# A change to a kernel

A Trainium2 kernel in raw Bass. Each change is traced through the code before it is run; then its result is given, and at the end why.

## The inputs

From the reference program:

~~~python
D_MODEL = 1024
BATCH = 1
SEQ = 256
DEPTH = 2
CHUNK = 64
Q_BLOCK = 128
EPS = 1e-6
A_HEADS = 4
A_QK_DIM = 32
A_V_DIM = 64
B_HEADS = 6
B_DIM = 64
CONV_WIDTH = 4
C_HEADS = 6
C_Q_LORA = 192
C_KV_LORA = 128
C_NOPE = 64
C_ROPE = 32
C_V_DIM = 64
ROPE_THETA = 10000.0
D_MIX = A_HEADS * A_V_DIM + B_HEADS * B_DIM + C_HEADS * C_V_DIM
IN_SIZES = (A_HEADS * A_QK_DIM, A_HEADS * A_QK_DIM, A_HEADS * A_QK_DIM, A_HEADS * A_QK_DIM, A_HEADS * A_V_DIM,
            B_HEADS * B_DIM, B_HEADS * B_DIM, B_HEADS * B_DIM, B_HEADS * B_DIM, B_HEADS, B_HEADS,
            C_Q_LORA, C_KV_LORA, C_ROPE)
IN_WIDTH = sum(IN_SIZES)
D_FF = 3584
N_EXPERTS = 8
TOP_K = 2
EXPERT_BLOCK = 256
kernel_name = "hybrid_hymba_diff_mlstm_mla_moe_block"
~~~

The reference program's inputs, by name, type and shape:

~~~text
x: float32 [1, 256, 1024]
c: float32 [1, 1024]
positions: int32 [1, 256]
w_ada: float32 [2, 2, 1024, 3072]
b_ada: float32 [2, 2, 3072]
g_norm: float32 [2, 4, 1024]
w_in: float32 [2, 1024, 2668]
w_out: float32 [2, 1024, 1024]
lam_q1: float32 [2, 32]
lam_k1: float32 [2, 32]
lam_q2: float32 [2, 32]
lam_k2: float32 [2, 32]
g_diff: float32 [2, 64]
w_conv: float32 [2, 4, 768]
b_conv: float32 [2, 768]
b_igate: float32 [2, 6]
b_fgate: float32 [2, 6]
g_mlstm: float32 [2, 384]
g_q_lat: float32 [2, 192]
g_kv_lat: float32 [2, 128]
w_uq: float32 [2, 192, 576]
w_ukv: float32 [2, 128, 768]
w_gate_d: float32 [1, 1024, 3584]
w_up_d: float32 [1, 1024, 3584]
w_down_d: float32 [1, 3584, 1024]
w_router: float32 [1, 1024, 8]
b_router: float32 [1, 8]
w_gate_e: float32 [1, 8, 1024, 3584]
w_up_e: float32 [1, 8, 1024, 3584]
w_down_e: float32 [1, 8, 3584, 1024]
~~~

## The kernel

This version passes the check below. Parts that the changes do not touch are left out, as marked.

~~~python
from contextlib import ExitStack
import numpy as np
import concourse.bass as bass
from concourse import mybir
F32 = mybir.dt.float32
F32R = mybir.dt.float32r
I32 = mybir.dt.int32
U32 = mybir.dt.uint32
ALU = mybir.AluOpType
ACT = mybir.ActivationFunctionType
AX = mybir.AxisListType
P = 128
T, D, L = 256, 1024, 2
TB = T // P
KD = D // P
CHUNK, EPS = 64, 1e-6
AH, AQ, AV = 4, 32, 64
BH, BD, CW = 6, 64, 4
CH, CQL, CKV, CN, CR, CV = 6, 192, 128, 64, 32, 64
FF, NE = 3584, 8
# ... lines 21 to 26 left out
ARENA = 23808
SLOTS, SW = 7, 256
FT = FF // P
STAGES = FT // 2
EARLY = SLOTS - D // SW
USES = 3 * STAGES
SPLITS = 5
# ... lines 34 to 39 stand in the diff
TWO_PI = 2.0 * np.pi
PI_1 = 6.28125
PI_2 = float(np.float32(np.floor((TWO_PI - PI_1) * 2 ** 22) / 2 ** 22))
PI_3 = float(np.float32(TWO_PI - PI_1 - PI_2))
PI_LOW = 3.1415925
def const_table():
    t = np.zeros((P, C_END), np.float32)
# ... lines 47 to 61 left out
def weight_uses():
# ... lines 63 to 67 left out
    def mixer(l):
# ... lines 69 to 94 left out
def pack_weights(inputs):
# ... lines 96 to 99 left out
    parts = []
# ... lines 101 to 182 left out
def build(nc, ap, out, ypairs):
# ... lines 184 to 187 left out
    expert_at = {u: i for i, u in enumerate(expert_list)}
# ... lines 189 to 195 left out
    with ExitStack() as ctx:
        def sb(name, shape, dt=F32):
            return ctx.enter_context(nc.sbuf_tensor(name, shape, dt))
        def ps(name, shape):
            return ctx.enter_context(nc.psum_tensor(name, shape, F32))
        def sem(name):
            return ctx.enter_context(nc.semaphore(name))
        Y = ps("Y", [P, 4, 512])
        PG = ps("PG", [P, 2, 512])
        TRB = ps("TRB", [P, 2, 512])
        pj = [Y[:, 0, :], Y[:, 1, :]]
        sc = [Y[:, 2, :], Y[:, 3, :], PG[:, 0, :], PG[:, 1, :]]
        tr = [TRB[:, 0, :], TRB[:, 1, :]]
        Yf = Y[:, :, :].rearrange("p b c -> p (b c)")
        Yk = Yf.rearrange("p (k t) -> p k t", k=KD)
        with nc.sbuf_tensor("ring_parts", [P, SLOTS, KD * SW], F32R) as ring_parts:
            pass
        ring = sb("ring", [P, SLOTS, KD, SW])
        xT = sb("xT", [P, KD, T])
        hT = sb("hT", [P, KD, T])
        with nc.sbuf_tensor("scr_parts", [P, KD * T], F32R) as scr_parts:
            pass
        scr = sb("scr", [P, KD, T])
        with nc.sbuf_tensor("h_parts", [P, 2, KD, T], F32R) as h_parts:
# ... lines 220 to 232 stand in the diff
        root_ = sb("root_", [P, TB])
        diag = sb("diag", [P, TB, P])
        mod = sb("mod", [P, 2 * L, 24])
        gs = sb("gs", [P, 2 * L, KD])
        gg = sb("gg", [P, 2 * L, KD])
# ... lines 238 to 242 left out
        gdr = sb("gdr", [P, L])
        gd = sb("gd", [P, L])
        bg = sb("bg", [BH, L, 2])
        rbias = sb("rbias", [P, NE])
        wr = sb("wr", [P, KD, 32])
# ... lines 248 to 259 stand in the diff
        rden = sb("rden", [P, 12])
        aK = sb("aK", [P, 12])
        em = sb("em", [P, 12])
        nm = sb("nm", [P, 14, 2])
        se = sb("se", [P, 14, 2])
        rc = sb("rc", [P, 14, 2])
        with nc.sbuf_tensor("parts", [P, ARENA], F32R) as parts:
            pass
        arena = sb("arena", [P, ARENA])
        cnt = sb("cnt", [P, NE], I32)
# ... lines 270 to 281 stand in the diff
            if len(dims) == 3:
                a = a.rearrange("p (a b c) -> p a b c", a=dims[0], b=dims[1])
            return a
        wuq = cut("mixer", 2, CH * (CN + CR))
        wukv = cut("mixer", CH * (CN + CV))
        qkA = cut("mixer", 4, T)
        va = cut("mixer", TB, AH * AV)
# ... lines 289 to 315 left out
        sg = cut("dense", 2, T)
        act_parts = parts[:, 0:4 * T].rearrange("p (a b t) -> p a b t", a=2, b=2)
        act_hi, act_lo = act_parts[:, 0, :, :], act_parts[:, 1, :, :]
        w_parts = [parts[:, 4 * T + i * KD * SW:4 * T + (i + 1) * KD * SW] for i in range(2 * SPLITS)]
        w_hi, w_lo = w_parts[:SPLITS], w_parts[SPLITS:]
        h_hi, h_lo = h_parts[:, 0, :, :], h_parts[:, 1, :, :]
        def cut_parts(user, *dims):
# ... lines 323 to 355 stand in the diff
        y1 = scr.rearrange("p k t -> p (k t)").rearrange("p (b d) -> p b d", b=TB)
        y2 = tok
        ring_at = top["ffn"]
        ring_e = [ring[:, (n_before + i) % SLOTS, :, :] for i in range(SLOTS)] + [cut("ffn", KD, SW) for _ in range(SLOTS_E - SLOTS)]
# ... lines 360 to 366 stand in the diff
        iota = con[:, C_IOTA:C_IOTA + PAIRS]
        strip_sum = con[:, C_SEL:C_SEL + NE]
        gn = pcol[:, 0, 0:64].rearrange("p (l s k) -> p l s k", l=L, s=4)
        wc = pcol[:, 0, 64:112].rearrange("p (l j i) -> p l j i", l=L, j=CW)
        bc = pcol[:, 0, 112:124].rearrange("p (l i) -> p l i", l=L)
# ... lines 372 to 398 left out
        landed_e = [sem(f"landed_e{i}") for i in range(SLOTS_E)]
# ... lines 400 to 444 left out
        gu_full = sem("gu_full")
        silu_done = sem("silu_done")
        act_ready = sem("act_ready")
        down_done = sem("down_done")
# ... lines 449 to 458 left out
        xe_ready = sem("xe_ready")
# ... lines 460 to 464 left out
        y_summed = sem("y_summed")
        ysq_ready = sem("ysq_ready")
        msq_ready = sem("msq_ready")
        end_rstd = sem("end_rstd")
        conv_hi = sem("conv_hi")
# ... lines 470 to 479 stand in the diff
        xg_banks = [PG[:, 0, :], PG[:, 1, :], Y[:, 0, :], Y[:, 1, :], Y[:, 2, :], Y[:, 3, :]] + tr
        xtok_banks = [[PG[:, 0, :], PG[:, 1, :]], tr]
        KINDS = ("gate", "up", "down")
        def dense_use(kind, s):
# ... lines 484 to 525 left out
        def blocks(n):
            return [(j, min(P, n - j * P)) for j in range((n + P - 1) // P)]
        def gate_up_of(m, u):
            w = SW if m > 32 else P
            if m == P:
                return PG[:, u % 2, 0:w], PG[:, u % 2, w:2 * w], slice(0, P), w
            return PG[0:P // 2, u % 2, 0:w], PG[P // 2:P, u % 2, 0:w], slice(P // 2, P), w
        def turned_of(m, u):
            bank = tr[u % 2]
            if m == 32:
                return bank[:, P // 2:P].rearrange("p (f t) -> p f t", f=2)
            return bank[:, 0:2 * P].rearrange("p (f t) -> p f t", f=2)[:, :, P - m:P]
        def units(n):
            bl = blocks(n)
            return [(s * len(bl) + j, s, j, m) for s in range(STAGES) for j, m in bl]
        def outputs(j, m):
            if m == P:
                return [(Y[:, 2 * j + h, :], h * 512, 512) for h in range(2)]
            n = P // m
            w = D // n
            return [(Y[i * m:(i + 1) * m, 2 * j + 2 * i // n, 0:w], i * w, w) for i in range(n)]
        def at_unit(e, n, u):
            return e * FT + (FT + (u + 1) * (2 // len(blocks(n))))
        def at_own(e, n, u):
            return e * FT + (u + 1) * (2 // len(blocks(n)))
        def turns(n):
            bl = [(j, m) for j, m in blocks(n)]
            return [(i, j, m) for i, (j, m) in enumerate(sorted(bl, key=lambda x: x[1]))]
# ... lines 554 to 563 left out
        def _(sp):
# ... lines 565 to 573 left out
            for u, (kind, a, b) in enumerate(uses):
# ... lines 575 to 577 left out
                slot = ring[:, slot_of[u], :, :]
                if n < KD * SW:
                    slot = slot[:, :, 0:n // KD]
                else:
                    slot = slot.rearrange("p k c -> p (k c)")
# ... lines 583 to 587 left out
            def expert_use(i, e):
                slot = ring_e[i % SLOTS_E].rearrange("p k c -> p (k c)")
# ... lines 590 to 613 left out
        def _(pe):
# ... lines 615 to 679 left out
            def split_product(out_, w, x, c, first, last):
# ... lines 681 to 683 left out
                return mm(out_, w_lo[w][:, c], x[0], start=False, stop=last,
                          skip_group_check=True)
# ... lines 686 to 703 left out
            def mixer(l):
                def slot(name, c):
# ... lines 706 to 888 left out
                for h in range(BH):
                    bank = take_sc((("w", h), l))
                    sel = ident[0:BH, h:h + 1].to_broadcast([BH, P])
# ... lines 892 to 894 left out
                    mm(bank[:, T:T + P], ident, caus, start=False, stop=True,
                       skip_group_check=True).then_inc(sc_full, 1)
# ... lines 897 to 1014 left out
            mm(bank[:, 2 * NE:3 * NE], ones[:, :], Mm[:, 1, :], start=False, stop=True).then_inc(tr_full, 1)
# ... lines 1016 to 1028 left out
            pe.sem_inc(ye_ready, 2)
            def landed_unit(e, *unit):
                i = expert_at[unit]
                pe.wait_ge(landed_e[i % SLOTS_E], e * (16 * USES // SLOTS_E) + 16 * (i // SLOTS_E + 1))
                return ring_e[i % SLOTS_E].rearrange("p k c -> p (k c)")
            def turn(e, n, u, m):
                pe.wait_ge(act_ready, at_unit(e, n, u))
                if u >= 2:
                    pe.wait_ge(at_ready, at_own(e, n, u - 2))
                r, width = gate_up_of(m, u)[2:]
# ... lines 1039 to 1041 left out
                last.then_inc(tp_full, 2 // len(blocks(n)))
            def expert_whole(e, n):
                def gate_up(s):
                    w = [landed_unit(e, "gu", s, h).rearrange("p (k c) -> p k c", k=KD // 2) for h in range(2)]
                    if s >= 2:
                        pe.wait_ge(act_ready, at_unit(e, n, s - 2))
                    bank = PG[:, s % 2, :]
                    width = gate_up_of(n, s)[3]
# ... lines 1050 to 1053 left out
                    last.then_inc(gu_full, 2)
                def down(s):
                    w = landed_unit(e, "down", s).rearrange("p (f c) -> p f c", f=2)
                    pe.wait_ge(at_ready, at_own(e, n, s))
                    if s == 0:
                        pe.wait_ge(ye_ready, e * 2 + 2)
                    for f in range(2):
                        for o, c, width in outputs(0, n):
                            last = mm(o, actT[:, s % 2, f, 0:n], w[:, f, c:c + width],
                                      start=(s == 0 and f == 0), stop=(s == STAGES - 1 and f == 1))
                    last.then_inc(down_done, 2)
                for i in range(STAGES + 2):
                    if i < STAGES:
                        gate_up(i)
                    if 1 <= i <= STAGES:
                        turn(e, n, i - 1, n)
# ... lines 1070 to 1098 stand in the diff
                                      start=(opens and k == 0), stop=(closes and k == KD // 2 - 1))
# ... lines 1100 to 1109 stand in the diff
                        if u >= 2:
# ... lines 1111 to 1139 stand in the diff
                                last = mm(o, a[:, u % 2, f, :], w[:, f, c:c + width],
                                          start=(opens and s == 0 and f == 0), stop=(closes and s == STAGES - 1 and f == 1))
# ... lines 1142 to 1182 stand in the diff
                    last = nc.tensor.transpose(xtok_banks[b][k // 4][:, (k % 4) * P:(k % 4 + 1) * P],
                                               xT[:, k, b * P:(b + 1) * P], ident)
            last.then_inc(end_full, 1)
            pe.wait_ge(ye_ready, 2 * NE + 2)
            pe.wait_ge(diag8_ready, KD)
# ... lines 1188 to 1191 left out
        def _(act_e):
            ae = act_e
            def run(out_, in_, func, **kw):
                return nc.scalar.activation(out_, in_, func, **kw)
# ... lines 1196 to 1199 left out
            def squares_pre(n):
                for j in range(4):
# ... lines 1202 to 1205 left out
                    run(scr[:, 2 * j:2 * j + 2, :], xT[:, 2 * j:2 * j + 2, :], ACT.Square).then_inc(sq_ready, 1)
            def shift(n):
                for k in range(KD):
                    ae.wait_ge(hx_ready, KD * n + k + 1)
                    run(hT[:, k, :], hT[:, k, :], ACT.Identity, bias=mod[:, n, k:k + 1]).then_inc(h_ready, 1)
            def squares_post(n, ready, value):
                ae.wait_ge(ready, value)
                for j in range(4):
                    run(scr[:, 2 * j:2 * j + 2, :], Yk[:, 2 * j:2 * j + 2, :], ACT.Square).then_inc(sq_ready, 1)
            def ada_rows(third):
# ... lines 1216 to 1219 left out
                run(arow[:, ROW_SLOT[third], :], tr[TR.bank(name)][:, 0:SW], ACT.Copy).then_inc(tr_free[TR.bank(name)], 1)
            def mixer(l):
# ... lines 1222 to 1347 left out
            run(cos[CN:CN + CR, :], cos[CN:CN + CR, :], ACT.Sin).then_inc(rope_set, 1)
# ... lines 1349 to 1353 left out
            def split(d):
# ... lines 1355 to 1358 left out
                run(w_hi[d % SPLITS], ring[:, slot_of[u], :, :].rearrange("p k c -> p (k c)"),
                    ACT.Copy).then_inc(split_hi, 1)
            for i in range(2):
                k = slice(i * KD // 2, (i + 1) * KD // 2)
                ae.wait_ge(h_ready, KD + (i + 1) * KD // 2)
                run(h_hi[:, k, :], hT[:, k, :], ACT.Copy).then_inc(h_hi_ready, 1)
            for d in range(3):
                split(d)
            for t in range(FT):
                ae.wait_ge(gu_full, t + 1)
                if t >= 2:
                    ae.wait_ge(act_ready, t - 1)
                run(sg[:, t % 2, :], PG[:, t % 2, 0:T], ACT.Silu).then_inc(silu_done, 1)
# ... lines 1372 to 1386 left out
            run(gt2[:, :, 1], gt2[:, :, 0], ACT.Exp).then_inc(gap_exp, 1)
            ae.wait_ge(y_full, 4)
            for q in range(4):
                run(htok_hi[:, q // 2, (q % 2) * 512:(q % 2 + 1) * 512], Y[:, q, :], ACT.Copy).then_inc(htok_ready, 1)
            for k in range(0, KD, 2):
                ae.wait_ge(xg_full, k + 1)
                run(xs[:, k * PAIRS:(k + 1) * PAIRS], xg_banks[k], ACT.Copy).then_inc(xs_ready, 1)
            for b in range(TB):
                ae.sem_inc(y_stored[b], 16)
            ae.wait_ge(table_ready, 1)
            ae.wait_ge(xs_ready, KD)
            def silu(e, n, u, m):
                gate, up, r, width = gate_up_of(m, u)
                ae.wait_ge(gu_full, at_unit(e, n, u))
                if u >= 2:
                    ae.wait_ge(act_ready, at_unit(e, n, u - 2))
                run(sgK[r, u % 2, 0:width], gate, ACT.Silu).then_inc(silu_done, 2 // len(blocks(n)))
            def weights_hi(e, q):
                ae.wait_ge(landed_e[q % SLOTS_E], e * (16 * USES // SLOTS_E) + 16 * (q // SLOTS_E + 1))
                if q >= HI:
                    ae.wait_ge(hi_used, e * USES + (q - HI + 1))
                    ae.wait_ge(conv_lo, e * USES + (q - HI + 1))
                run(w_hi_e[q % HI], ring_e[q % SLOTS_E].rearrange("p k c -> p (k c)"), ACT.Copy).then_inc(conv_hi, 1)
            def turned_hi(e, n, u, m):
# ... lines 1411 to 1447 stand in the diff
                for j, m in blocks(n):
                    for piece, c, width in outputs(j, m):
                        if c < D // 2:
                            last = run(yeK[0:m, j, c:c + width], piece, ACT.Copy)
                last.then_inc(ye_ready, 1)
                ae.wait_ge(ye_ready, e * 2 + 4)
                start = ae.value_load(first[0:1, bass.ds(e, 1)], min_val=0, max_val=PAIRS)
                for j, m in blocks(n):
                    ae.dma_start(ypairs[bass.ds(start + j * P, m), :], yeK[0:m, j, :]).then_inc(y_stored[j], 16)
                if len(blocks(n)) == 1:
                    ae.sem_inc(y_stored[1], 16)
            experts(ae, "act", expert)
            for b in range(TB):
                ae.wait_ge(y_back[b], 32)
                run(y1[:, b, :], y1[:, b, :], ACT.Copy, scale=gt2[:, b, 0:1]).then_inc(y1_scaled, 1)
            for b in range(TB):
                ae.wait_ge(y_summed, b + 1)
                run(mixT[:, 4 * b:4 * b + 4, :].rearrange("p k t -> p (k t)"), y2[:, b, :], ACT.Square,
                    accum_out=msq[:, b:b + 1]).then_inc(ysq_ready, 1)
        @block.vector
        def _(ve):
# ... lines 1469 to 1483 left out
            def mean(kind, n):
                bank, free = tr_item(kind, n, "partial")
                V.tensor_copy(s4[:, :], bank[:, 0:T]).then_inc(free, 1)
                bank, free = tr_item(kind, n, "total")
                V.tensor_scalar(meps[:, :], bank[:, 0:TB], 1.0 / (32 * D), EPS, ALU.mult, ALU.add).then_inc(free, 1)
                ve.wait_ge(rstd_ready, RS[(kind, n)] + 1)
                for b in range(TB):
# ... lines 1491 to 1497 stand in the diff
                if n:
                    mean("pre", n)
# ... lines 1500 to 1512 stand in the diff
                    V.tensor_tensor(xT[:, k, :], xT[:, k, :], scr[:, k, :], ALU.add).then_inc(x_updv, 1)
            def ada(third):
                if third is None:
                    return
# ... lines 1517 to 1520 left out
                V.tensor_tensor(mod[:, n, m].rearrange("p (c j) -> p j c", j=2), cols,
                                bada[:, n, m].rearrange("p (c j) -> p j c", j=2), ALU.add).then_inc(free, 1)
# ... lines 1523 to 1529 left out
            def mixer(l):
# ... lines 1531 to 1565 left out
                V.tensor_scalar(ms[:, MS[("c", l)], 0:4], ss[:, :], EPS, None, ALU.add).then_inc(mean_ready, 1)
# ... lines 1567 to 1820 left out
            for q in range(4):
                o = slice((q % 2) * 512, (q % 2 + 1) * 512)
                ve.wait_ge(htok_ready, q + 1)
                V.tensor_tensor(htok_lo[:, q // 2, o], Y[:, q, :], htok_hi[:, q // 2, o].bitcast(F32),
                                ALU.subtract).then_inc(hlo_ready, 1)
# ... lines 1826 to 1846 left out
            for b in range(TB):
                V.scalar_tensor_tensor(sel[:, b, :], iota, slot[:, 2 * b + 1:2 * b + 2], sel[:, b, :].bitcast(F32),
                                       ALU.is_equal, ALU.add).then_inc(sel_ready, 1)
# ... lines 1850 to 1852 left out
            ve.sem_inc(table_ready, 1)
# ... lines 1854 to 1860 left out
            for k in range(1, KD, 2):
                ve.wait_ge(xg_full, k + 1)
                V.tensor_copy(xs[:, k * PAIRS:(k + 1) * PAIRS], xg_banks[k]).then_inc(xs_ready, 1)
            def gated(e, n, u, m):
                gate, up, r, width = gate_up_of(m, u)
                ve.wait_ge(silu_done, at_unit(e, n, u))
                V.tensor_tensor(actK[r, u % 2, 0:width], up, sgK[r, u % 2, 0:width],
                                ALU.mult).then_inc(act_ready, 2 // len(blocks(n)))
            def weights_lo(e, q):
                ve.wait_ge(conv_hi, e * USES + q + 1)
                V.tensor_tensor(w_lo_e[q % SLOTS_E], ring_e[q % SLOTS_E].rearrange("p k c -> p (k c)"),
                                w_hi_e[q % HI].bitcast(F32), ALU.subtract).then_inc(conv_lo, 1)
            def turned_lo(e, n, u, m):
                ve.wait_ge(athi_ready, at_own(e, n, u))
                if u >= 2:
                    ve.wait_ge(down_done, at_unit(e, n, u - 2))
                V.tensor_tensor(at_lo[:, u % 2, :, 0:m], turned_of(m, u), at_hi[:, u % 2, :, 0:m].bitcast(F32),
                                ALU.subtract).then_inc(at_ready, 2 // len(blocks(n)))
            def turned_whole(e, n, u, m):
                ve.wait_ge(tp_full, at_own(e, n, u))
                if u >= 2:
                    ve.wait_ge(down_done, at_unit(e, n, u - 2))
                V.tensor_copy(actT[:, u % 2, :, 0:m], turned_of(m, u)).then_inc(at_ready, 2 // len(blocks(n)))
            def expert_whole(e, n):
                for u, s, j, m in units(n):
                    gated(e, n, u, m)
# ... lines 1887 to 1930 stand in the diff
                for j, m in blocks(n):
                    for piece, c, width in outputs(j, m):
                        if c >= D // 2:
                            last = V.tensor_copy(yeK[0:m, j, c:c + width], piece)
                last.then_inc(ye_ready, 1)
# ... lines 1936 to 1938 left out
            for b in range(TB):
                ve.wait_ge(y1_scaled, b + 1)
                ve.wait_ge(y_back[b], 32)
                V.scalar_tensor_tensor(y2[:, b, :], y2[:, b, :], gt2[:, b, 3:4], y1[:, b, :], ALU.mult,
                                       ALU.add).then_inc(y_summed, 1)
            ve.wait_ge(end_full, 2)
            for b in range(TB):
                ve.wait_ge(ysq_ready, b + 1)
                V.tensor_scalar(msq[:, b:b + 1], msq[:, b:b + 1], 1.0 / D, EPS, ALU.mult, ALU.add).then_inc(msq_ready, 1)
# ... lines 1948 to 1959 left out
        def _(po):
# ... lines 1961 to 1963 left out
            def norm_roots(kind, n):
                po.wait_ge(*tr_done(kind, n, "total"))
                G.tensor_tensor(root_[:, :], meps[:, :], half[:, 0:TB], ALU.pow).then_inc(rstd_ready, 1)
            def update(n):
                for k in range(KD // 2):
                    po.wait_ge(upd_ready, KD * n + k + 1)
                    G.tensor_tensor(xT[:, k, :], xT[:, k, :], scr[:, k, :], ALU.add).then_inc(x_upd, 1)
            def mixer(l):
# ... lines 1972 to 1984 left out
                G.tensor_tensor(qcos[R, CH, :], zT[R, :], cos[R, :], ALU.mult).then_inc(qcos_ready, 1)
# ... lines 1986 to 1990 left out
                G.tensor_scalar(obt, obt, 1.0, 0.5, ALU.add, ALU.mult).then_inc(obt_ready, 1)
# ... lines 1992 to 2050 left out
~~~

## The check

Each version is built for the chip and then run in the instruction-level simulator with its race detector on. The run must end, and the outputs must be finite and agree with the reference within bounds. A version can fail by a data race, a semaphore race, a deadlock, NaN or inf, wrong values, a read of memory that it has not written, or a refusal by the build. The simulator fills memory that was never written with NaN and refuses most reads of bytes that still belong to an earlier tile.

## Change 1, to the kernel above

~~~diff
--- before.py
+++ after.py
@@ -34,6 +34,7 @@
 PARTS = SPLITS * 2 * (D // P) * SW + 4 * T
 NVAR = (32, 64, 128, 160, 192, 256)
 HI = 3
+WIDE = 192
 SLOTS_E = 2 * SLOTS
 C_ID, C_TRI, C_CAUS, C_MU, C_MK, C_IOTA, C_ROT, C_FREQ, C_SEL, C_END = 0, 128, 256, 384, 512, 640, 1152, 1184, 1185, 1193
 PAIRS = 2 * T
@@ -220,13 +221,13 @@
             pass
         tok = sb("tok", [P, TB, D])
         mixT = sb("mixT", [P, KD, T])
-        with nc.sbuf_tensor("con_parts", [P, C_END], F32R) as con_parts:
-            pass
         con = sb("con", [P, C_END])
         ones = sb("ones", [P, P])
         pcol = sb("pcol", [P, 2, P])
         ccol = sb("ccol", [P, KD, 32])
         s4 = sb("s4", [P, T])
+        with nc.sbuf_tensor("arow_parts", [P, 2 * SW], F32R) as arow_parts:
+            pass
         arow = sb("arow", [P, 2, SW])
         prow = arow[:, :, 0:P]
         meps = sb("meps", [P, TB])
@@ -248,12 +249,9 @@
         ms = sb("ms", [P, 3 * L, 12])
         rs = sb("rs", [P, 3 * L, 12])
         half = sb("half", [P, 12])
-        with nc.sbuf_tensor("rope_parts", [P, 4 * T], F32R) as rope_parts:
-            pass
-        rsb = sb("rsb", [P, T])
-        cos = sb("cos", [P, T])
-        sin = sb("sin", [P, T])
-        posi = sb("posi", [P, T], I32)
+        rope = sb("rope", [P, 4 * T])
+        rsb, cos, sin = (rope[:, i * T:(i + 1) * T] for i in range(3))
+        posi = rope[:, 3 * T:4 * T].bitcast(I32)
         ss = sb("ss", [P, 4])
         red = sb("red", [P, 12])
         den = sb("den", [P, 12])
@@ -270,12 +268,13 @@
         first = sb("first", [P, NE], I32)
         ix8 = sb("ix8", [P, TB, NE], U32)
         row_of = sb("row_of", [P, 2 * TB], U32)
-        top = {"mixer": 0, "dense": PARTS, "ffn": 0}
+        top = {"mixer": 0, "dense": PARTS, "ffn": 0, "route": 0}
         def cut(user, *dims):
             n = int(np.prod(dims))
-            a = arena[:, top[user]:top[user] + n]
+            a = (ccol_all if user == "route" else arena)[:, top[user]:top[user] + n]
             top[user] += n
             return shaped(a, *dims)
+        ccol_all = ccol[:, :, :].rearrange("p k c -> p (k c)")
         def shaped(a, *dims):
             if len(dims) == 2:
                 a = a.rearrange("p (a b) -> p a b", a=dims[0])
@@ -323,33 +322,34 @@
             at = top[user]
             cut(user, *dims)
             return shaped(parts[:, at:top[user]], *dims)
-        sel = shaped(parts[:, top["ffn"]:top["ffn"] + TB * PAIRS], TB, PAIRS)
-        w_hi_e = [scr_parts[:, :], h_parts[:, 0, :, :].rearrange("p k t -> p (k t)"), cut_parts("ffn", KD * SW)]
+        sel = cut_parts("ffn", TB, PAIRS)
+        cut("ffn", KD * SW - TB * PAIRS)
+        w_hi_e = [scr_parts[:, :], parts[:, 0:KD * SW], cut_parts("ffn", KD * SW)]
         assert len(w_hi_e) == HI
-        x_hi = [rope_parts[:, :].rearrange("p (k t) -> p k t", k=KD),
-                con_parts[:, C_TRI:C_TRI + KD * P].rearrange("p (k t) -> p k t", k=KD)]
-        x_lo = [h_parts[:, 1, :, j * P:(j + 1) * P] for j in range(TB)]
-        sgK = cut("ffn", 2, SW)
-        actK = cut("ffn", 2, SW)
+        x_hi, x_lo = ([h_parts[:, i, :, j * P:(j + 1) * P] for j in range(TB)] for i in range(2))
+        sgK, actK = (shaped(rope[:, i * 2 * SW:(i + 1) * 2 * SW], 2, SW) for i in range(2))
         at_at = top["ffn"]
         actT = cut("ffn", 2, 2, P)
         at_hi = shaped(parts[:, at_at:top["ffn"]], 2, 2, P)
-        at_lo = cut_parts("ffn", 2, 2, P)
+        at_lo = shaped(arow_parts[:, :], 2, 2, P)
         xs = cut("ffn", KD * PAIRS + PAIRS)
-        lg = cut("ffn", TB, NE)
-        mx8 = cut("ffn", TB, NE)
-        ixf = cut("ffn", TB, NE)
-        gt2 = cut("ffn", TB, 4)
-        oh = cut("ffn", TB, 2, NE)
-        ohp = cut("ffn", TB, 2, NE)
-        Mm = cut("ffn", TB, NE)
-        pos = cut("ffn", TB, NE)
-        total = cut("ffn", NE)
-        upto = cut("ffn", NE)
-        zero8 = cut("ffn", NE)
-        slot = cut("ffn", 2 * TB)
-        msq = cut("ffn", TB)
-        rstd = cut("ffn", TB)
+        lg = cut("route", TB, NE)
+        mx8 = cut("route", TB, NE)
+        ixf = cut("route", TB, NE)
+        gt2 = cut("route", TB, 4)
+        oh = cut("route", TB, 2, NE)
+        ohp = cut("route", TB, 2, NE)
+        Mm = cut("route", TB, NE)
+        pos = cut("route", TB, NE)
+        total = cut("route", NE)
+        upto = cut("route", NE)
+        zero8 = cut("route", NE)
+        slot = cut("route", 2 * TB)
+        msq = cut("route", TB)
+        rstd = cut("route", TB)
+        wide_lo = con[:, C_TRI:C_TRI + 4 * WIDE].rearrange("p (b t) -> p b t", b=4)
+        wide_gu = shaped(rope[:, 0:4 * WIDE], 2, 2, WIDE)
+        wide_act = wide_gu[:, :, 1, :]
         xe = mixT
         yeK = hT.rearrange("p k t -> p (k t)").rearrange("p (b d) -> p b d", b=TB)
         htok_hi, htok_lo = (h_parts[:, i, :, :].rearrange("p k t -> p (k t)").rearrange("p (b d) -> p b d", b=TB) for i in range(2))
@@ -360,7 +360,7 @@
         w_lo_e = [ring_parts[:, (n_before + i) % SLOTS, :] for i in range(SLOTS)]
         w_lo_e += [parts[:, ring_at + i * KD * SW:ring_at + (i + 1) * KD * SW] for i in range(SLOTS_E - SLOTS)]
         diag8 = ring_e[SLOTS][:, :, 0:P]
-        assert max(top.values()) <= ARENA, top
+        assert max(top.values()) <= ARENA and top["route"] <= KD * 32, top
         ident = con[:, C_ID:C_ID + P]
         tri = con[:, C_TRI:C_TRI + P]
         caus = con[:, C_CAUS:C_CAUS + P]
@@ -470,10 +470,10 @@
         conv_lo = sem("conv_lo")
         x_split = sem("x_split")
         hi_used = sem("hi_used")
-        raw_used = sem("raw_used")
         athi_ready = sem("athi_ready")
         tp_full = sem("tp_full")
         at_ready = sem("at_ready")
+        low_copied = sem("low_copied")
         ye_ready = sem("ye_ready")
         out_ready = sem("out_ready")
         out_done = sem("out_done")
@@ -1070,29 +1070,74 @@
                     if i >= 2:
                         down(i - 2)
                 pe.sem_inc(hi_used, USES)
-                pe.sem_inc(raw_used, STAGES)
+            def hi_ready(e, q):
+                pe.wait_ge(conv_hi, e * USES + q + 1)
+            def lo_ready(e, q):
+                pe.wait_ge(conv_lo, e * USES + q + 1)
+            def expert_wide(e, n):
+                banks = [PG[:, 0, :], PG[:, 1, :], tr[0], tr[1]]
+                def gate_up_half(s, h):
+                    q = expert_at["gu", s, h]
+                    hi = w_hi_e[q % HI].rearrange("p (k g f c) -> p k f g c", k=KD // 2, g=2, f=2)
+                    lo = w_lo_e[q % SLOTS_E].rearrange("p (k g f c) -> p k f g c", k=KD // 2, g=2, f=2)
+                    hi_ready(e, q)
+                    for i, bank in enumerate(banks):
+                        both = bank[:, 0:2 * n].rearrange("p (v t) -> p v t", v=2)
+                        for k in range(KD // 2):
+                            last = mm(both, hi[:, k, i // 2, i % 2, :], h_parts[:, :, h * KD // 2 + k, 0:n],
+                                      start=(h == 0 and k == 0), stop=False, skip_group_check=True)
+                    last.then_inc(hi_used, 1)
+                    lo_ready(e, q)
+                    for i, bank in enumerate(banks):
+                        for k in range(KD // 2):
+                            last = mm(bank[:, 0:n], lo[:, k, i // 2, i % 2, :], h_parts[:, 0, h * KD // 2 + k, 0:n],
+                                      start=False, stop=(h == 1 and k == KD // 2 - 1), skip_group_check=True)
+                    if h == 1:
+                        last.then_inc(gu_full, 2)
+                def down_rest(s):
+                    w = landed_unit(e, "down", s).rearrange("p (f c) -> p f c", f=2)
+                    pe.wait_ge(act_ready, e * FT + FT + 2 * s + 2)
+                    if s == 0:
+                        pe.wait_ge(ye_ready, e * 2 + 2)
+                    for f in range(2):
+                        for o, c, width in outputs(1, n - P):
+                            last = mm(o, wide_act[:, f, P:n], w[:, f, c:c + width],
+                                      start=(s == 0 and f == 0), stop=(s == STAGES - 1 and f == 1))
+                    last.then_inc(down_done, 1)
+                def down_part(s, a, w, opens=False, closes=False):
+                    w = w.rearrange("p (f c) -> p f c", f=2)
+                    for f in range(2):
+                        for o, c, width in outputs(0, P):
+                            last = mm(o, a[:, s % 2, f, :], w[:, f, c:c + width],
+                                      start=(opens and s == 0 and f == 0), stop=(closes and s == STAGES - 1 and f == 1))
+                    return last
+                def down(s):
+                    q = expert_at["down", s]
+                    hi_ready(e, q)
+                    pe.wait_ge(at_ready, e * FT + 2 * s + 2)
+                    down_part(s, at_hi, w_hi_e[q % HI], opens=True)
+                    down_part(s, at_lo, w_hi_e[q % HI]).then_inc(hi_used, 1)
+                    lo_ready(e, q)
+                    down_part(s, at_hi, w_lo_e[q % SLOTS_E], closes=True).then_inc(down_done, 1)
+                pe.wait_ge(x_split, e * 4 + 4)
+                for s in range(STAGES + 1):
+                    if s < STAGES:
+                        if s:
+                            pe.wait_ge(act_ready, e * FT + FT + 2 * s - 1)
+                        gate_up_half(s, 0)
+                    if s:
+                        down_rest(s - 1)
+                    if s < STAGES:
+                        gate_up_half(s, 1)
+                    if s:
+                        down(s - 1)
+                pe.sem_inc(tp_full, FT)
             def expert_split(e, n):
                 bl = turns(n)
                 step = 2 // len(bl)
-                whole = [b for b in bl if b[2] < P]
-                parted = [b for b in bl if b[2] == P]
-                def hi_ready(q):
-                    pe.wait_ge(conv_hi, e * USES + q + 1)
-                def lo_ready(q):
-                    pe.wait_ge(conv_lo, e * USES + q + 1)
-                def gate_up_whole(s, h):
-                    w = landed_unit(e, "gu", s, h).rearrange("p (k c) -> p k c", k=KD // 2)
-                    for i, j, m in whole:
-                        width = gate_up_of(m, i)[3]
-                        for k in range(KD // 2):
-                            for g in range(P // m):
-                                last = mm(PG[g * m:(g + 1) * m, i, 0:width], xe[:, h * KD // 2 + k, j * P:j * P + m],
-                                          w[:, k, g * width:(g + 1) * width],
-                                          start=(h == 0 and k == 0), stop=(h == 1 and k == KD // 2 - 1))
-                        last.then_inc(*((gu_full, step) if h else (raw_used, 1)))
                 def gate_up_part(s, h, x, w, opens=False, closes=False):
                     w = w.rearrange("p (k c) -> p k c", k=KD // 2)
-                    for i, j, m in parted:
+                    for i, j, m in bl:
                         bank = PG[:, (s * len(bl) + i) % 2, :]
                         for k in range(KD // 2):
                             last = mm(bank, x[j][:, h * KD // 2 + k, :], w[:, k, :],
@@ -1100,10 +1145,6 @@
                         if closes:
                             last.then_inc(gu_full, step)
                     return last
-                def gate_up_low(s, h):
-                    q = expert_at["gu", s, h]
-                    lo_ready(q)
-                    gate_up_part(s, h, x_hi, w_lo_e[q % SLOTS_E], closes=(h == 1))
                 def gate_up(s):
                     for i, j, m in bl:
                         u = s * len(bl) + i
@@ -1111,29 +1152,18 @@
                             pe.wait_ge(act_ready, at_unit(e, n, u - 2))
                     for h in range(2):
                         q = expert_at["gu", s, h]
-                        if whole:
-                            gate_up_whole(s, h)
-                        hi_ready(q)
+                        hi_ready(e, q)
                         if s == 0 and h == 0:
                             pe.wait_ge(x_split, e * 4 + 2)
                         gate_up_part(s, h, x_hi, w_hi_e[q % HI], opens=(h == 0))
                         if s == 0 and h == 0:
                             pe.wait_ge(x_split, e * 4 + 4)
                         gate_up_part(s, h, x_lo, w_hi_e[q % HI]).then_inc(hi_used, 1)
-                        if not whole:
-                            gate_up_low(s, h)
-                def down_whole(s):
-                    w = landed_unit(e, "down", s).rearrange("p (f c) -> p f c", f=2)
-                    for i, j, m in whole:
-                        pe.wait_ge(at_ready, at_own(e, n, s * len(bl) + i))
-                        for f in range(2):
-                            for o, c, width in outputs(j, m):
-                                last = mm(o, actT[:, i, f, 0:m], w[:, f, c:c + width],
-                                          start=(s == 0 and f == 0), stop=(s == STAGES - 1 and f == 1))
-                        last.then_inc(down_done, step)
+                        lo_ready(e, q)
+                        gate_up_part(s, h, x_hi, w_lo_e[q % SLOTS_E], closes=(h == 1))
                 def down_part(s, a, w, opens=False, closes=False):
                     w = w.rearrange("p (f c) -> p f c", f=2)
-                    for i, j, m in parted:
+                    for i, j, m in bl:
                         u = s * len(bl) + i
                         for f in range(2):
                             for o, c, width in outputs(j, m):
@@ -1142,41 +1172,27 @@
                         if closes:
                             last.then_inc(down_done, step)
                     return last
-                def down_low(s):
-                    q = expert_at["down", s]
-                    lo_ready(q)
-                    down_part(s, at_hi, w_lo_e[q % SLOTS_E], closes=True)
                 def down(s):
                     q = expert_at["down", s]
                     if s == 0:
                         pe.wait_ge(ye_ready, e * 2 + 2)
-                    if whole:
-                        down_whole(s)
-                    hi_ready(q)
+                    hi_ready(e, q)
                     pe.wait_ge(at_ready, at_own(e, n, s * len(bl) + len(bl) - 1))
                     down_part(s, at_hi, w_hi_e[q % HI], opens=True)
                     down_part(s, at_lo, w_hi_e[q % HI]).then_inc(hi_used, 1)
-                    if not whole:
-                        down_low(s)
+                    lo_ready(e, q)
+                    down_part(s, at_hi, w_lo_e[q % SLOTS_E], closes=True)
                 for s in range(STAGES + 1):
                     if s < STAGES:
                         gate_up(s)
-                        if whole:
-                            gate_up_low(s, 0)
                     if s:
                         down(s - 1)
-                    if s < STAGES and whole:
-                        gate_up_low(s, 1)
-                    if s and whole:
-                        down_low(s - 1)
                     if s < STAGES:
                         for i, j, m in bl:
                             turn(e, n, s * len(bl) + i, m)
-                if not whole:
-                    pe.sem_inc(raw_used, STAGES)
             def expert(e, n):
                 pe.wait_ge(xe_ready, e + 1)
-                (expert_split if n >= P else expert_whole)(e, n)
+                (expert_whole if n < P else expert_split if n % P == 0 else expert_wide)(e, n)
             experts(pe, "pe", expert)
             for b in range(TB):
                 for k in range(KD):
@@ -1411,37 +1427,53 @@
                 ae.wait_ge(tp_full, at_own(e, n, u))
                 if u >= 2:
                     ae.wait_ge(down_done, at_unit(e, n, u - 2))
-                run(at_hi[:, u % 2, :, 0:m], turned_of(m, u), ACT.Copy).then_inc(athi_ready, 2 // sum(m == P for i, j, m in turns(n)))
+                run(at_hi[:, u % 2, :, 0:m], turned_of(m, u), ACT.Copy).then_inc(athi_ready, 2 // len(blocks(n)))
             def expert_whole(e, n):
                 for u, s, j, m in units(n):
                     silu(e, n, u, m)
                 ae.sem_inc(conv_hi, USES)
                 ae.sem_inc(athi_ready, FT)
+                ae.sem_inc(low_copied, STAGES)
+            def expert_wide(e, n):
+                def evict(s):
+                    ae.wait_ge(gu_full, e * FT + FT + 2 * s + 2)
+                    for i, pair in enumerate((PG, TRB)):
+                        last = run(wide_lo[:, 2 * i:2 * i + 2, 0:n], pair[:, :, n:2 * n], ACT.Copy)
+                    last.then_inc(low_copied, 1)
+                    ae.wait_ge(act_ready, e * FT + FT + 2 * s + 1)
+                    run(wide_gu[:, :, 0, 0:n], wide_gu[:, :, 0, 0:n], ACT.Silu).then_inc(silu_done, 2)
+                    ae.wait_ge(act_ready, e * FT + FT + 2 * s + 2)
+                    run(at_hi[:, s % 2, :, :], wide_act[:, :, 0:P], ACT.Copy).then_inc(athi_ready, 2)
+                for q in range(HI):
+                    weights_hi(e, q)
+                for s in range(STAGES):
+                    if s == 0:
+                        weights_hi(e, expert_at["gu", 1, 1])
+                    elif s < STAGES - 1:
+                        weights_hi(e, expert_at["gu", s + 1, 0])
+                    evict(s)
+                    if 0 < s < STAGES - 1:
+                        weights_hi(e, expert_at["gu", s + 1, 1])
+                    weights_hi(e, expert_at["down", s])
             def expert_split(e, n):
                 bl = turns(n)
-                mixed = bl[0][2] < P
-                done = 2 if mixed else HI + 1
+                done = HI + 1
                 for q in range(done):
                     weights_hi(e, q)
                 for s in range(STAGES):
                     for i, j, m in bl:
                         silu(e, n, s * len(bl) + i, m)
-                        if mixed and i == 0 and s < STAGES - 1:
-                            for h in range(2):
-                                weights_hi(e, expert_at["gu", s + 1, h])
-                    if mixed:
-                        weights_hi(e, expert_at["down", s])
-                    while not mixed and done < min(3 * s + 5, USES):
+                    while done < min(3 * s + 5, USES):
                         weights_hi(e, done)
                         done += 1
                     for i, j, m in bl:
-                        if m == P:
-                            turned_hi(e, n, s * len(bl) + i, m)
-                    if not mixed and done < USES:
+                        turned_hi(e, n, s * len(bl) + i, m)
+                    if done < USES:
                         weights_hi(e, done)
                         done += 1
+                ae.sem_inc(low_copied, STAGES)
             def expert(e, n):
-                (expert_split if n >= P else expert_whole)(e, n)
+                (expert_whole if n < P else expert_split if n % P == 0 else expert_wide)(e, n)
                 ae.wait_ge(down_done, e * FT + 2 * FT)
                 for b in range(TB):
                     ae.wait_ge(y_stored[b], e * 16 + 16)
@@ -1491,7 +1523,7 @@
                     last = V.tensor_scalar(diag[:, b, :], ident, root_[:, b:b + 1], None, ALU.mult)
                 last.then_inc(diag_ready, 1)
                 bank, free = tr_item(kind, n, "laid")
-                V.tensor_copy(rsb[:, :], bank[:, 0:T]).then_inc(free, 1)
+                V.tensor_copy(rsb, bank[:, 0:T]).then_inc(free, 1)
                 ve.wait_ge(*tr_done(kind, n, "laid"))
                 settle()
             def pre(n):
@@ -1500,13 +1532,13 @@
                     ve.wait_ge(x_upd, KD // 2 * n)
                     ve.wait_ge(x_updv, KD // 2 * n)
                 for k in range(KD):
-                    V.scalar_tensor_tensor(hT[:, k, :], xT[:, k, :], gs[:, n, k:k + 1], rsb[:, :],
+                    V.scalar_tensor_tensor(hT[:, k, :], xT[:, k, :], gs[:, n, k:k + 1], rsb,
                                            ALU.mult, ALU.mult).then_inc(hx_ready, 1)
                 ada(ADA_NORM[n])
             def post(n):
                 mean("post", n)
                 for k in range(KD):
-                    V.scalar_tensor_tensor(scr[:, k, :], Yk[:, k, :], gg[:, n, k:k + 1], rsb[:, :],
+                    V.scalar_tensor_tensor(scr[:, k, :], Yk[:, k, :], gg[:, n, k:k + 1], rsb,
                                            ALU.mult, ALU.mult).then_inc(upd_ready, 1)
                 for k in range(KD // 2, KD):
                     ve.wait_ge(upd_ready, KD * n + k + 1)
@@ -1887,44 +1919,66 @@
                     turned_whole(e, n, u, m)
                 ve.sem_inc(conv_lo, USES)
                 ve.sem_inc(x_split, 4)
+            def expert_wide(e, n):
+                ve.wait_ge(xe_ready, e + 1)
+                V.tensor_copy(h_parts[:, 0, :, 0:n], xe[:, :, 0:n]).then_inc(x_split, 2)
+                ve.wait_ge(x_split, e * 4 + 2)
+                V.tensor_tensor(h_parts[:, 1, :, 0:n], xe[:, :, 0:n], h_parts[:, 0, :, 0:n].bitcast(F32),
+                                ALU.subtract).then_inc(x_split, 2)
+                def gated_wide(s):
+                    ve.wait_ge(low_copied, e * STAGES + (s + 1))
+                    if s:
+                        ve.wait_ge(at_ready, e * FT + 2 * s)
+                    for f, pair in enumerate((PG, TRB)):
+                        last = V.tensor_tensor(wide_gu[:, f, :, 0:n], pair[:, :, 0:n], wide_lo[:, 2 * f:2 * f + 2, 0:n], ALU.add)
+                    last.then_inc(act_ready, 1)
+                    ve.wait_ge(silu_done, e * FT + FT + 2 * s + 2)
+                    V.tensor_tensor(wide_act[:, :, 0:n], wide_act[:, :, 0:n], wide_gu[:, :, 0, 0:n],
+                                    ALU.mult).then_inc(act_ready, 1)
+                    ve.wait_ge(athi_ready, e * FT + 2 * s + 2)
+                    V.tensor_tensor(at_lo[:, s % 2, :, :], wide_act[:, :, 0:P], at_hi[:, s % 2, :, :].bitcast(F32),
+                                    ALU.subtract).then_inc(at_ready, 2)
+                def down_lo(s):
+                    ve.wait_ge(down_done, e * FT + FT + 2 * s + 1)
+                    weights_lo(e, expert_at["down", s])
+                for q in range(HI):
+                    weights_lo(e, q)
+                for s in range(STAGES):
+                    if s == 0:
+                        weights_lo(e, expert_at["gu", 1, 1])
+                    else:
+                        down_lo(s - 1)
+                        if s < STAGES - 1:
+                            weights_lo(e, expert_at["gu", s + 1, 0])
+                    gated_wide(s)
+                    if 0 < s < STAGES - 1:
+                        weights_lo(e, expert_at["gu", s + 1, 1])
+                down_lo(STAGES - 1)
             def expert_split(e, n):
                 bl = turns(n)
-                parted = [b for b in bl if b[2] == P]
-                mixed = len(parted) < len(bl)
                 ve.wait_ge(xe_ready, e + 1)
-                for i, j, m in parted:
-                    V.tensor_copy(x_hi[j], xe[:, :, j * P:(j + 1) * P]).then_inc(x_split, 2 // len(parted))
+                for i, j, m in bl:
+                    V.tensor_copy(x_hi[j], xe[:, :, j * P:(j + 1) * P]).then_inc(x_split, 2 // len(bl))
                 ve.wait_ge(x_split, e * 4 + 2)
-                for i, j, m in parted:
+                for i, j, m in bl:
                     V.tensor_tensor(x_lo[j], xe[:, :, j * P:(j + 1) * P], x_hi[j].bitcast(F32),
-                                    ALU.subtract).then_inc(x_split, 2 // len(parted))
-                done = 0 if mixed else HI + 1
+                                    ALU.subtract).then_inc(x_split, 2 // len(bl))
+                done = HI + 1
                 for q in range(done):
                     weights_lo(e, q)
                 for s in range(STAGES):
-                    if mixed:
-                        ve.wait_ge(raw_used, e * STAGES + (s + 1))
-                        weights_lo(e, expert_at["gu", s, 0])
-                        ve.wait_ge(gu_full, at_unit(e, n, 2 * s))
-                        weights_lo(e, expert_at["gu", s, 1])
                     for i, j, m in bl:
-                        if mixed and i == 1 and s:
-                            ve.wait_ge(down_done, at_unit(e, n, 2 * s - 2))
-                            weights_lo(e, expert_at["down", s - 1])
                         gated(e, n, s * len(bl) + i, m)
-                    while not mixed and done < min(3 * s + 5, USES):
+                    while done < min(3 * s + 5, USES):
                         weights_lo(e, done)
                         done += 1
                     for i, j, m in bl:
-                        (turned_lo if m == P else turned_whole)(e, n, s * len(bl) + i, m)
-                    if not mixed and done < USES:
+                        turned_lo(e, n, s * len(bl) + i, m)
+                    if done < USES:
                         weights_lo(e, done)
                         done += 1
-                if mixed:
-                    ve.wait_ge(down_done, at_unit(e, n, 2 * STAGES - 2))
-                    weights_lo(e, expert_at["down", STAGES - 1])
             def expert(e, n):
-                (expert_split if n >= P else expert_whole)(e, n)
+                (expert_whole if n < P else expert_split if n % P == 0 else expert_wide)(e, n)
                 ve.wait_ge(down_done, e * FT + 2 * FT)
                 for b in range(TB):
                     ve.wait_ge(y_stored[b], e * 16 + 16)
~~~

### Trace

1. Hunks in order.
- `WIDE = 192` added.
- `con_parts` dropped; `arow_parts` (512 columns, F32R) placed under `arow`.
- `rope` (1024 columns) replaces `rsb`, `cos`, `sin`, `posi`.
- `cut` gains a user "route" that cuts from `ccol`.
- `w_hi_e[1]`, `x_hi`, `sgK`, `actK` and `at_lo` move; `wide_lo`, `wide_gu`, `wide_act` are new.
- The arena assert gains a route term.
- `raw_used` goes, `low_copied` comes.
- PE: `expert_wide` is added; `expert_split` loses its mixed branches.
- ACT: `evict`, with the weight copies placed around it. DVE: `gated_wide`, `down_lo`. `rsb[:, :]` becomes `rsb`.

2. Space. "ffn": `sel` 1024, pad 1024, third hi slot 2048, `actT` 512, `xs` 8*512+512 = 4608, so 9216. Seven extra ring slots are 7*2048 = 14336. The total is 23552 against ARENA 23808, leaving 256 columns, 1024 bytes. Route: 16+16+16+8+32+32+16+16+8+8+8+4+2+2 = 184 against 256. `wide_lo` covers con columns 128 to 896, inside 1193. `rope` keeps the four old tensors' bytes, and `arow` and `arow_parts` are both 2048 bytes. It fits.

3. Do the moved buffers meet live data? `w_hi_e[1]` at parts 0:2048 covers `sel`. ACT holds `ae.wait_ge(xs_ready, KD)` before the experts, and every `xs` piece follows the product that reads `sel`. `h_parts` held `htok`, and `sgK`/`wide_gu` cover `rsb` and `cos`; their writers come behind `xe_ready` or `gu_full`. `wide_lo` covers `tri`, `caus`, the `C_MU` and `C_MK` tables and the first 256 columns of `iota`, also overwritten by the old `x_hi[1]`; its first write waits on `gu_full`. The last `ccol` readers, the producer of `xe_ready` and the ring refill waits are left out, so no fault can be shown there.

4. Shapes of the wide product. A gate/up unit has 4 k x 512 columns. `"p (k g f c) -> p k f g c"` gives c = 2048/16 = 128, and `hi[:, k, i // 2, i % 2, :]` is f = i//2, g = i%2. Banks PG0, PG1 take f=0 gate and up; TRB0, TRB1 take f=1. The moving operand is [P,2,n]: 320 or 384 columns, inside one 512-column bank. Hi weights times (x_hi, x_lo) land in both halves, then lo times x_hi adds into 0:n. Only n = 160 and 192 reach this path.

5. Accumulation flags: `start` only at h=0, k=0 clears the bank once, writing both halves; later products add. Columns n:2n never see `stop=True`. Does that lose data? The Trainium skill's PSUM page says the last flag acts as 0x0, and the group check is skipped. No loss.

6. Stage counters, e=0. `gu_full` rises by 2 per stage from 28: `evict(0)` waits 30, `evict(6)` 42, `evict(13)` 56. `act_ready`: add 29, multiply 30; stage 13 gives 55 and 56. PE waits `e * FT + FT + 2 * s - 1`: s=1 is 29, s=13 is 53, exactly after the add of stage s-1. `down_done`: `down_rest` gives 29, `down` 30, ending at 56. `athi_ready` and `at_ready` add 28, `x_split` 4, `hi_used` 28+14 = 42 = USES, `tp_full` 28 in one sum, `low_copied` 14 on all three paths.

7. PSUM conflict? `evict` reads n:2n of four banks and only then raises `low_copied`; DVE waits for it before reading 0:n, and PE waits for the DVE add before overwriting. One engine is in those banks at a time. The add takes one PSUM input and one SBUF input, which is legal. At the start of every expert after the first the earlier readers are covered by the `act_ready` and `at_ready` waits before the last down products.

8. `wide_gu`: add, in-place Silu after the +1, multiply after `silu_done`, `at_hi` copy after the +2, `at_lo` after `athi_ready`. Can the add of stage s overwrite `wide_act[:, f, P:n]` under `down_rest(s-1)`? DVE runs `down_lo(s-1)` first, waiting `FT + 2(s-1) + 1`: at s=1 it is 29, raised by `down_rest(0)`. That closes it, and also guards raw down weights, which `weights_lo` overwrites in place.

9. `at_hi[s % 2]` against `down(s-2)`: that product is issued in PE iteration s-1, before `gate_up_half(s, 1)` raises `gu_full`. The TensorE page has matmuls completing in program order, so ACT's wait covers it. For `at_lo`, the `down_done` wait of 2(s-1)+1 does so too. `wide_lo` is rewritten only after `gu_full(s)`, behind PE's wait on the previous add.

10. Weight order. ACT emits q 0,1,2, gu(1,1), down 0, gu(2,0), gu(2,1), down 1: the order of the old mixed branch, so gu(s,0)=3s-1, gu(s,1)=3s for s≥1, down(s)=3s+4, with gu(13,1)=39, down 12 = 40, down 13 = 41. DVE emits 0,1,2,3, then 4,5,6, then 7,8,9, up to 40 and 41. PE consumes hi in the same order.

11. Deadlock at s=1? ACT q=5 needs q=2 used: PE runs gu(1,0) once `act_ready` is 29. DVE needs `down_rest(0)`, which needs 30, then conv_hi 5, given after `evict(0)`. DVE q=5 needs ACT q=5. `evict(1)` needs gu(1,1), whose lo is DVE q=3, already made. `gated_wide(1)` then proceeds. ACT q=7 needs hi_used 5, which is `down(0)`, with at_ready 2 and q=4 lo present. A middle trip s=6: ACT q=20 needs gu(6,0)=17 used, and its lo was made before `gated_wide(5)`. q=22 needs down(5)=19, used in iteration 6.

12. Last trip: DVE s=13 waits down_done 28+25 = 53 from `down_rest(12)`, behind gu(13,0) whose lo (38) came before `gated_wide(12)`. Then 40, `gated_wide(13)`, and 41 after `down_rest(13)`. ACT gives 41 after `evict(13)`, needing q=38 used. No cycle.

13. Output rows. `outputs(1, 32)` gives four quadrants over banks 2 and 3, 256 columns each; `outputs(1, 64)` gives two halves of 512. Different quadrants start separate groups. The `ye_ready` wait stands before the first write to Y.

14. Split path: n=128 increments 2, n=256 increments 1 per block on `athi_ready`, and `x_split` reaches 4. `x_hi` and `x_lo` rewrites follow the previous expert's full `down_done`. The sequential hi and lo order is retained. `raw_used` has no remaining printed user.

15. Weighing: every printed count, shape and reuse closes. The riskiest new access is the stage s add into `wide_gu` over `down_rest(s-1)`, closed by `ve.wait_ge(down_done, e * FT + FT + 2 * s + 1)` in `down_lo`. The residue is the timing of `ccol` readers in lines left out. The forecast is a pass.

Verdict before the run: it passes the check (chance of passing: 77 in 100).

### Result

The version passed the check. It also gave the right result on a Trainium2 chip.

## Why change 1 passed

A near version read memory that it had not written, or went out of bounds:

~~~text
RuntimeError: Attempt to read data for sbuf tensor h_parts (id: 12) accessed memory that's potentially conflicting with
  - tok_parts (line 222, 
~~~

From that version to this one (the hunks that bear on the fault; 5 others are left out):

~~~diff
--- before.py
+++ after.py
@@ -220,6 +220,4 @@
         with nc.sbuf_tensor("h_parts", [P, 2, KD, T], F32R) as h_parts:
             pass
-        with nc.sbuf_tensor("tok_parts", [P, TB * D], F32R) as tok_parts:
-            pass
         tok = sb("tok", [P, TB, D])
         mixT = sb("mixT", [P, KD, T])
@@ -322,34 +323,32 @@
             cut(user, *dims)
             return shaped(parts[:, at:top[user]], *dims)
-        sel = shaped(parts[:, top["ffn"]:top["ffn"] + TB * PAIRS], TB, PAIRS)
-        w_hi_e = [scr_parts[:, :], tok_parts[:, :], cut_parts("ffn", KD * SW)]
+        sel = cut_parts("ffn", TB, PAIRS)
+        cut("ffn", KD * SW - TB * PAIRS)
+        w_hi_e = [scr_parts[:, :], parts[:, 0:KD * SW], cut_parts("ffn", KD * SW)]
         assert len(w_hi_e) == HI
         x_hi, x_lo = ([h_parts[:, i, :, j * P:(j + 1) * P] for j in range(TB)] for i in range(2))
-        gate_at = top["ffn"]
-        sgK = cut("ffn", 2, SW)
-        actK = cut("ffn", 2, SW)
+        sgK, actK = (shaped(rope[:, i * 2 * SW:(i + 1) * 2 * SW], 2, SW) for i in range(2))
         at_at = top["ffn"]
         actT = cut("ffn", 2, 2, P)
         at_hi = shaped(parts[:, at_at:top["ffn"]], 2, 2, P)
-        at_lo = cut_parts("ffn", 2, 2, P)
+        at_lo = shaped(arow_parts[:, :], 2, 2, P)
         xs = cut("ffn", KD * PAIRS + PAIRS)
-        lg = cut("ffn", TB, NE)
-        mx8 = cut("ffn", TB, NE)
-        ixf = cut("ffn", TB, NE)
-        gt2 = cut("ffn", TB, 4)
-        oh = cut("ffn", TB, 2, NE)
-        ohp = cut("ffn", TB, 2, NE)
-        Mm = cut("ffn", TB, NE)
-        pos = cut("ffn", TB, NE)
-        total = cut("ffn", NE)
-        upto = cut("ffn", NE)
-        zero8 = cut("ffn", NE)
-        slot = cut("ffn", 2 * TB)
-        msq = cut("ffn", TB)
-        rstd = cut("ffn", TB)
+        lg = cut("route", TB, NE)
+        mx8 = cut("route", TB, NE)
+        ixf = cut("route", TB, NE)
+        gt2 = cut("route", TB, 4)
+        oh = cut("route", TB, 2, NE)
+        ohp = cut("route", TB, 2, NE)
+        Mm = cut("route", TB, NE)
+        pos = cut("route", TB, NE)
+        total = cut("route", NE)
+        upto = cut("route", NE)
+        zero8 = cut("route", NE)
+        slot = cut("route", 2 * TB)
+        msq = cut("route", TB)
+        rstd = cut("route", TB)
         wide_lo = con[:, C_TRI:C_TRI + 4 * WIDE].rearrange("p (b t) -> p b t", b=4)
-        wide_gu = shaped(arena[:, gate_at:gate_at + 4 * WIDE], 2, 2, WIDE)
-        wide_sg = rope[:, 0:2 * WIDE].rearrange("p (f t) -> p f t", f=2)
-        wide_act = rope[:, 2 * WIDE:4 * WIDE].rearrange("p (f t) -> p f t", f=2)
+        wide_gu = shaped(rope[:, 0:4 * WIDE], 2, 2, WIDE)
+        wide_act = wide_gu[:, :, 1, :]
         xe = mixT
         yeK = hT.rearrange("p k t -> p (k t)").rearrange("p (b d) -> p b d", b=TB)
~~~

The easiest place to break is byte sharing. By the code, `h_parts` is released before `tok` and `mixT` are allocated. Its 4096 columns therefore lie over both, if a freed address is reused: half 0 over `tok`, half 1 over `mixT`, which is `xe`. The change puts `x_hi` in half 0; `x_lo` stays in half 1, as before, and is made in place over `xe`, after `ve.wait_ge(x_split, e * 4 + 2)`.

Half 0 was weight slot 1 before the change, while `x_hi` lay in the rope and con views. Now `w_hi_e = [scr_parts[:, :], parts[:, 0:KD * SW], ...]` moves that slot away, and `cut_parts("ffn", TB, PAIRS)` plus the pad reserves its 2048 columns.

The near version had `tok_parts[:, :]` as slot 1, on the same bytes as `x_hi`. A weight copy into slot 1 (q = 1, 4, 7 and so on) thus overwrote operands that later gate/up products read; the message does not say which copy it was. The message names `h_parts` read against `tok_parts`; the reading product is likely a PE one. The rule, bytes belonging to the name that last wrote them, comes from the check's text and the message.

Storing the gates in `rope` adds in-place reuse: `if s: ve.wait_ge(at_ready, e * FT + 2 * s)` holds the add behind the earlier `at_lo` read, and `down_lo` holds it behind `down_rest`.

The trace in hindsight. The forecast was right. Steps 6 to 12 carried it, by recounting the semaphores and the weight order, and their waits close those risks. The main one was missed: step 3 says only "`h_parts` held `htok`", never that its halves cover `tok` and `mixT`, so the in-place `x_lo` and slot 1's leaving half 0 to `x_hi` went unweighed. Step 10 is false in "down(s)=3s+4" for the last stage: that gives 43, while the last use is 41; it holds only to s=12. Step 3 is short in "cover `rsb` and `cos`": `wide_gu` is 768 columns and reaches `sin` too. Step 8 omits the added `at_ready` wait. Step 3's `ccol` doubt and step 10's order rested on left-out lines; the passing run settles the `ccol` doubt for this input.

To carry over. When a change moves operands between tensors that are allocated, released and overlaid by others, work out which later tensors lie on the same bytes and check that no weight slot or scratch shares them while the operand is still read.
